# A change to a kernel

A Trainium2 kernel in Tile. Each change is traced through the code before it is run; then its result is given, and at the end why.

## The inputs

From the reference program:

~~~python
D_MODEL = 1024
BATCH = 1
SEQ = 256
DEPTH = 2
N_A = DEPTH // 2
N_B = DEPTH - N_A
CONV_W = 3
N_HEADS = 8
HEAD_DIM = D_MODEL // N_HEADS
BLOCK = 256
TOPK = 3
Q_CHUNK = 32
ROT_DIM = HEAD_DIM // 4
ROPE_THETA = 500000.0
MEM_LEN = 256
MEM_HEADS = 4
MEM_HEAD_DIM = D_MODEL // MEM_HEADS
D_FF = ((8 * D_MODEL + 3 * 256 - 1) // (3 * 256)) * 256
EPS = 1e-6
kernel_name = "yoco_shortconv_moba_hybrid"
_drawn_inputs = setup_inputs
def setup_inputs(seed: int = 0) -> dict:
    key = jax.random.key(seed)
    ks = jax.random.split(key, 24)
    f32 = jnp.float32
    def w(k, shape, fan_in):
        return jax.random.normal(k, shape, f32) * (fan_in ** -0.5)
    def gain(k, shape):
        return 1.0 + 0.02 * jax.random.normal(k, shape, f32)
    x = jax.random.normal(ks[0], (BATCH, SEQ, D_MODEL), f32)
    mem = jax.random.normal(ks[1], (BATCH, MEM_LEN, D_MODEL), f32)
    offset = jax.random.randint(ks[2], (BATCH, 1), 0, 8192, dtype=jnp.int32)
    positions = offset + jnp.arange(SEQ, dtype=jnp.int32)[None, :]
    return {
        "x": x,
        "mem": mem,
        "positions": positions,
        "norm_mix": gain(ks[3], (DEPTH, D_MODEL)),
        "norm_mem": gain(ks[4], (DEPTH, D_MODEL)),
        "norm_memkv": gain(ks[5], (DEPTH, D_MODEL)),
        "norm_ffn": gain(ks[6], (DEPTH, D_MODEL)),
        "norm_final": gain(ks[7], (D_MODEL,)),
        "conv_w_in": w(ks[8], (N_A, D_MODEL, 3 * D_MODEL), D_MODEL),
        "conv_w": w(ks[9], (N_A, CONV_W, D_MODEL), CONV_W),
        "conv_w_out": w(ks[10], (N_A, D_MODEL, D_MODEL), D_MODEL),
        "kv_norm": gain(ks[11], (D_MODEL,)),
        "w_kv": w(ks[12], (D_MODEL, 2 * D_MODEL), D_MODEL),
        "moba_w_q": w(ks[13], (N_B, D_MODEL, D_MODEL), D_MODEL),
        "moba_w_o": w(ks[14], (N_B, D_MODEL, D_MODEL), D_MODEL),
        "mem_w_q": w(ks[15], (DEPTH, D_MODEL, D_MODEL), D_MODEL),
        "mem_w_kv": w(ks[16], (DEPTH, D_MODEL, 2 * D_MODEL), D_MODEL),
        "mem_w_o": w(ks[17], (DEPTH, D_MODEL, D_MODEL), D_MODEL),
        "ffn_w_gu": w(ks[18], (DEPTH, D_MODEL, 2 * D_FF), D_MODEL),
        "ffn_w_down": w(ks[19], (DEPTH, D_FF, D_MODEL), D_FF),
    }
def setup_inputs(seed=0):
    import zlib
    import numpy as np
    out = dict(_drawn_inputs(seed))
    spreads = {}
    factors = {'norm_mem': 8.0, 'norm_memkv': 8.0, 'norm_ffn': 3.506, 'norm_final': 2.867, 'kv_norm': 8.0}
    for name, (base, spread) in spreads.items():
        noise = np.random.default_rng([zlib.crc32(name.encode()), seed]).standard_normal(out[name].shape)
        drawn = base * np.exp(spread * noise) if base else spread * noise
        out[name] = __import__('jax').numpy.asarray(drawn.astype(out[name].dtype))
    for name, factor in factors.items():
        out[name] = (out[name] * factor).astype(out[name].dtype)
    return out
~~~

## The kernel

This version passes the check below. Parts that the changes do not touch are left out, as marked.

~~~python
import math
from contextlib import ExitStack
import numpy as np
import concourse.bass as bass
import concourse.tile as tile
from concourse import mybir
from concourse._compat import with_exitstack
from concourse.masks import make_identity
F32 = mybir.dt.float32
F32R = mybir.dt.float32r
BF16 = mybir.dt.bfloat16
I32 = mybir.dt.int32
AF = mybir.ActivationFunctionType
OP = mybir.AluOpType
AX = mybir.AxisListType
P = 128
D = 1024
KD = D // P
T = 256
NH = 8
MH = 4
ROT = 32
HR = ROT // 2
DFF = 2816
NP = DFF // 256
EPS = 1e-6
MASKED = -1e30
LAG = 3
ROW_PAIRS = 2
RAWS = 5
WBUFS = 10
HALVES = 8
PAIRS = 4
SLACK = 100
COLD = 4700
HOLD = 300
AMPLE = 4
BANKWISE = 5
class Clock:
    COST = {"act": (50, 0.875), "dve": (67, 1.04), "pool": (460, 0.0)}
    def __init__(self):
        self.free = dict(pe=1300.0, act=0.0, dve=0.0, pool=0.0, dma=0.0)
        self.writes = {}
        self.last = 0.0
        self.table = None
    @property
    def now(self):
        return self.free["pe"]
    @staticmethod
    def span(ap):
        if ap.space == bass.MemoryType.PSUM:
            return ap.tensor.name, 0, 0
        return ap.tensor.name, ap.offset, ap.offset + sum(st * (n - 1) for st, n in ap.ap[1:])
    def ready(self, ap):
        name, a, b = self.span(ap)
        return max((t for c, d, t in self.writes.get(name, ()) if c <= b and a <= d), default=0.0)
    def note(self, engine, ns, outs, ins, latency=140):
        if engine == "pe" and self.now < COLD:
            ns *= 2
        start = max([self.free[engine]] + [self.ready(i) for i in ins])
        self.free[engine] = start + ns
        self.last = start + ns + latency
        for o in outs:
            name, a, b = self.span(o)
            kept = [w for w in self.writes.get(name, ()) if not (a <= w[0] and w[1] <= b)]
            self.writes[name] = kept + [(a, b, self.last)]
class Timed:
    def __init__(self, clock, name, engine):
        self.clock, self.name, self.engine = clock, name, engine
    def __getattr__(self, op):
        call = getattr(self.engine, op)
        def issue(out, *args, **kw):
            extra = [kw[k] for k in ("accum_out",) if kw.get(k) is not None]
            ins = [a for a in list(args) + list(kw.values()) if isinstance(a, bass.AP)]
            fixed, each = self.clock.COST[self.name]
            aps = sum(math.prod(a.shape[1:]) == 1 for a in ins)
            wide = max([math.prod(a.shape[1:]) for a in [out] + ins])
            for func in args:
                if func in (AF.Exp, AF.Silu, AF.Sin) and func != self.clock.table:
                    self.clock.table = func
                    fixed += 1280
            self.clock.note(self.name, fixed + each * wide + 80 * aps, [out] + extra,
                            [a for a in ins if not any(a is e for e in extra)])
            return call(out, *args, **kw)
        return issue
class Side:
    def __init__(self, clock, **free):
        self.clock = clock
        self.open = []
        self.free = free
        self.feed = None
    def start(self, gen):
        item = [0.0, gen, False, False, False]
        self.open.append(item)
        self.step(item, self.clock.last)
        return item
    def step(self, item, last=0.0):
# ... lines 98 to 100 left out
        try:
            self.clock.last = last
            pause = next(item[1])
            item[0] = self.clock.last if pause is None else self.clock.now + pause
            item[4] = pause == 0
        except StopIteration:
# ... lines 107 to 109 left out
    def poll(self):
        for item in sorted(self.open, key=lambda i: i[0]):
            if not item[2] and item[0] <= self.clock.now:
                self.step(item)
        soon = any(self.clock.now <= i[0] <= self.clock.now + HOLD for i in self.open)
        self.feed.pump(soon)
    def others(self, item=None):
        for other in list(self.open):
            if other is not item and not other[2]:
                self.step(other)
    def finish(self, item):
        while not item[2]:
            self.step(item)
            if not item[2] and item[4]:
                self.others(item)
    def hold(self, kind):
        while not self.free[kind]:
            yield 0
        self.free[kind] -= 1
    def grab(self, kind):
        while not self.free[kind]:
            self.others()
        self.free[kind] -= 1
    def give(self, kind):
        self.free[kind] += 1
class Feed:
    def __init__(self, clock, items, load, high, low):
        self.clock, self.items, self.load, self.high, self.low = clock, items, load, high, low
        self.loaded = self.highs = self.lows = self.taken = self.freed = 0
        self.raw, self.ready = {}, {}
        self.hooks = {}
        self.limit = 5
    def load_to(self, n):
        while self.loaded < min(n, self.limit, len(self.items)):
            for hook in self.hooks.pop(self.loaded, ()):
                hook()
            self.raw[self.loaded] = self.load(self.items[self.loaded])
            self.loaded += 1
    def next_high(self):
        n = self.highs
        assert n - self.freed < WBUFS
        self.clock.free["act"] = max(self.clock.free["act"], self.clock.now)
        self.load_to(n + 1)
        self.ready[n] = self.high(self.items[n], self.raw[n])
        self.highs += 1
    def next_low(self):
        n = self.lows
        self.low(self.items[n], self.raw.pop(n), *self.ready[n])
        self.lows += 1
        self.load_to(self.lows + RAWS)
    def pump(self, soon):
        if soon and self.lows - self.taken >= AMPLE:
            return
        now, free = self.clock.now, self.clock.free
        n = self.lows
        if n < self.highs and free["dve"] <= now + SLACK and self.clock.ready(self.ready[n][0]) <= now + SLACK:
            self.next_low()
        n = self.highs
        if n < self.loaded and n - self.freed < WBUFS and free["act"] <= now + SLACK:
            if self.clock.ready(self.raw[n]) <= now + SLACK:
                self.next_high()
    def split_next(self):
        self.next_high()
        self.next_low()
    def take(self, name):
        n = self.taken
        assert self.items[n]["name"] == name, (name, self.items[n]["name"])
        self.taken += 1
        while self.highs <= n:
            self.next_high()
        while self.lows <= n:
            self.next_low()
        return self.ready.pop(n)
    def free(self, n=1):
        self.freed += n
class Act:
    def __init__(self, side, units):
        self.side, self.units, self.jobs = side, units, {}
    def parts(self, k, c=slice(None)):
        return [self.units[k // 4][:, k % 4, r, c] for r in range(2)]
    def need(self, k, halves=(0, 1)):
        for h in halves:
            for key in ((h, k // 4), (h, ("head", k // 2))):
                for job in self.jobs.pop(key, ()):
                    self.side.finish(job)
    def add_job(self, h, g, job):
        self.jobs.setdefault((h, g), []).append(job)
@with_exitstack
def yoco_kernel(
    ctx: ExitStack,
    tc: tile.TileContext,
    x, mem, positions, norm_mix, norm_mem, norm_memkv, norm_ffn, norm_final,
    conv_w_in, conv_w, conv_w_out, kv_norm, w_kv, moba_w_q, moba_w_o,
    mem_w_q, mem_w_kv, mem_w_o, ffn_w_gu, ffn_w_down, out,
):
    nc = tc.nc
    inv_freq = [float(np.float32(500000.0 ** (-2.0 * i / ROT))) for i in range(HR)]
    const = ctx.enter_context(tc.tile_pool(name="const", bufs=1))
    raws = ctx.enter_context(tc.tile_pool(name="raws", bufs=RAWS))
    wts = ctx.enter_context(tc.tile_pool(name="wts", bufs=WBUFS))
    acts = ctx.enter_context(tc.tile_pool(name="acts", bufs=8))
    halves = ctx.enter_context(tc.tile_pool(name="halves", bufs=HALVES))
    gains = ctx.enter_context(tc.tile_pool(name="gains", bufs=1))
    small = ctx.enter_context(tc.tile_pool(name="small", bufs=4))
    pairs = ctx.enter_context(tc.tile_pool(name="pairs", bufs=PAIRS))
    feat = ctx.enter_context(tc.tile_pool(name="feat", bufs=2))
    ps_acc = ctx.enter_context(tc.tile_pool(name="ps_acc", bufs=4, space=bass.MemoryType.PSUM))
    ps_gu = ctx.enter_context(tc.tile_pool(name="ps_gu", bufs=2, space=bass.MemoryType.PSUM))
    ps_tp = ctx.enter_context(tc.tile_pool(name="ps_tp", bufs=2, space=bass.MemoryType.PSUM))
    ctx.enter_context(tc.manual_schedule())
    clock = Clock()
    vector, scalar, pool = (Timed(clock, n, e) for n, e in
                            (("dve", nc.vector), ("act", nc.scalar), ("pool", nc.gpsimd)))
    side = Side(clock, tp=2, gu=2, half=HALVES, pair=PAIRS)
    def acc_tile(name):
        return ps_acc.tile([P, 512], F32, tag="acc", name=name)
    def gu_tile(name):
        return ps_gu.tile([P, 2, T], F32, tag="gu", name=name)
    def tp_tile(name):
        return ps_tp.tile([P, 4, P], F32, tag="tp", name=name)
    def half_tile(name, shape=(P, 512)):
        side.grab("half")
        return held_half(name, shape)
    def held_half(name, shape=(P, 512)):
        return halves.tile(list(shape), F32, tag="half", name=name)
    def new_act(name):
        return Act(side, [acts.tile([P, 4, 2, T], F32R, tag="unit", name=f"{name}_{g}") for g in range(2)])
    def unit_f32(name, shape):
        return acts.tile(shape, F32, tag="unit", name=name)
    def tok(h):
        return slice(h * P, (h + 1) * P)
    def bank(b):
        return slice(b * 512, (b + 1) * 512)
    def mm(o, l, r, start, stop, ns):
        nc.tensor.matmul(o, l, r, start=start, stop=stop)
        clock.note("pe", ns, [o], [l, r], 200)
    def transpose(o, i):
        nc.tensor.transpose(o, i, ident[:i.shape[0], :i.shape[0]])
        clock.note("pe", 109, [o], [i], 200)
    def mm3(o, a, b, start, stop):
        ns = 0.4167 * math.prod(b[0].shape[1:]) + 2
        mm(o, a[0], b[1], start, False, ns)
        side.poll()
        mm(o, a[1], b[0], False, False, ns)
        side.poll()
        mm(o, a[0], b[0], False, stop, ns)
    def load(dst, src):
        nc.sync.dma_start(dst, src)
        clock.free["dma"] = max(clock.free["dma"], clock.now + 1100)
        clock.note("dma", 1.43 * math.prod(dst.shape[1:]), [dst], [], 900)
    def row_plan(name, w, c0, gain=None, pieces=1):
        return [dict(name=f"{name}_{k}", src=w[k * P:(k + 1) * P, c0:c0 + D], a=1, b=D,
                     gain=None if gain is None else (gain, k), pieces=pieces if k < 2 else 1) for k in range(KD)]
    def col_plan(name, w, c0):
        return [dict(name=f"{name}_{g}", src=w[g * 512:(g + 1) * 512, c0:c0 + T], a=4, b=T, gain=None, pieces=1)
                for g in range(2)]
    def load_chunk(it):
        raw = raws.tile([P, it["a"], it["b"]], F32, tag="raw", name=f"raw_{it['name']}")
        src = it["src"].rearrange("(a p) n -> p a n", p=P)
        n = it["b"] // it["pieces"]
        for i in range(it["pieces"]):
            load(raw[:, :, i * n:(i + 1) * n], src[:, :, i * n:(i + 1) * n])
        return raw
    def split(hi, lo, src):
        scalar.copy(hi, src)
        vector.tensor_sub(lo, src, hi)
    def chunk_pieces(it):
        n = it["b"] // it["pieces"]
        return [slice(i * n, (i + 1) * n) for i in range(it["pieces"])]
    def split_high(it, raw):
        hi = wts.tile([P, it["a"], it["b"]], F32R, tag="hi", name=f"hi_{it['name']}")
        lo = wts.tile([P, it["a"], it["b"]], F32R, tag="lo", name=f"lo_{it['name']}")
        for c in chunk_pieces(it):
            if it["gain"] is None:
                scalar.copy(hi[:, :, c], raw[:, :, c])
            else:
                scalar.activation(hi[:, :, c], raw[:, :, c], AF.Copy, scale=gain_col(*it["gain"]))
        return hi, lo
    def split_low(it, raw, hi, lo):
        for c in chunk_pieces(it):
            if it["gain"] is None:
                vector.tensor_sub(lo[:, :, c], raw[:, :, c], hi[:, :, c])
            else:
                vector.scalar_tensor_tensor(lo[:, :, c], raw[:, :, c], gain_col(*it["gain"]), hi[:, :, c],
                                            op0=OP.mult, op1=OP.subtract)
    def ffn_steps():
        steps, n = [], 0
        for jp in range(NP):
            steps.append(("gu", jp))
            while jp >= ROW_PAIRS and n < min(jp - 2, NP - LAG):
                steps.append(("down", n))
                n += 1
        return steps, list(range(n, NP))
    def ffn_plan(l):
        steps, last = ffn_steps()
        plan = []
        for kind, jp in steps + [("down", jp) for jp in last]:
            if kind == "gu":
                plan += col_plan(f"wg{l}_{jp}", ffn_w_gu[l], jp * T)
                plan += col_plan(f"wu{l}_{jp}", ffn_w_gu[l], DFF + jp * T)
            else:
                for k in (2 * jp, 2 * jp + 1):
                    plan.append(dict(name=f"wd{l}_{k}", src=ffn_w_down[l][k * P:(k + 1) * P, :], a=1, b=D,
                                     gain=None, pieces=1))
        return plan
    def q_plan(l):
        return [it for jp in range(4) for it in col_plan(f"mq{l}_{jp}", mem_w_q[l], jp * T)]
# ... lines 317 to 325 left out
    plan += q_plan(1) + row_plan("mo1", mem_w_o[1], 0) + ffn_plan(1)
    feed = side.feed = Feed(clock, plan, load_chunk, split_high, split_low)
    def mm_rows(acc, act, k, h, w, b, start, stop):
        act.need(k, (h,))
        mm3(acc, act.parts(k, tok(h)), [r[:, 0, bank(b)] for r in w], start, stop)
        side.poll()
    def mm_cols(acc, act, w, j):
        for k in range(KD):
            act.need(k)
            x_both = act.units[k // 4][:, k % 4].rearrange("p r t -> p (r t)")
            hi, lo = (r[:, k % 4, j * P:(j + 1) * P] for r in w[k // 4])
            mm(acc.rearrange("p r t -> p (r t)"), hi, x_both, k == 0, False, 0.4167 * 2 * T + 2)
            side.poll()
            mm(acc[:, 0, :], lo, act.parts(k)[0], False, k == KD - 1, 0.4167 * T + 2)
            side.poll()
    def col_sum(acc, t):
        scalar.copy(t, acc[:, 1, :])
        yield
        vector.tensor_add(t, t, acc[:, 0, :])
        yield
    STRAIGHT = [(0, k, b) for k in range(KD) for b in range(2)] + \
        [(1, k, b) for k in range(BANKWISE) for b in range(2)] + \
        [(1, k, b) for b in range(2) for k in range(BANKWISE, KD)]
    LATE = [(0, k, b) for k in range(6) for b in range(2)] + [(1, k, b) for k in range(2) for b in range(2)] + \
# ... lines 350 to 352 left out
    def proj_rows(act, name, done, order=STRAIGHT):
        chunks, accs = {}, {}
        for h, k, b in order:
            if (h, b) not in accs:
                accs[h, b] = acc_tile(f"acc_{name}_{h}_{b}")
            if k not in chunks:
                chunks[k] = feed.take(f"{name}_{k}")
            if h == 1 and b == 1:
                feed.free()
            mm_rows(accs[h, b], act, k, h, chunks[k], b, k == 0, k == KD - 1)
            if k == KD - 1:
                done(h, b, accs[h, b])
# ... lines 365 to 381 left out
    def split_steps(hi, lo, pt, kind="tp"):
        scalar.copy(hi, pt)
        yield
        vector.tensor_sub(lo, pt, hi)
        side.give(kind)
        yield
    def square_half(src, ss, b):
        junk = small.tile([P, 512], BF16, tag="junk", name="junk", bufs=2)
        scalar.activation(junk[:, :src.shape[1]], src, AF.Square, accum_out=ss[:, b:b + 1])
    def rstd_from(ss, rs):
        part = small.tile([P, 1], F32, tag="msp", name="msp")
        vector.tensor_scalar(part, ss[:, 0:1], 1.0 / D, EPS, op0=OP.mult, op1=OP.add)
        ms = small.tile([P, 1], F32, tag="ms", name="ms")
        vector.tensor_scalar(ms, ss[:, 1:2], 1.0 / D, part, op0=OP.mult, op1=OP.add)
        pool.tensor_tensor(rs, ms, neg_half, op=OP.pow)
    def load_gain(vec, name):
        g = gains.tile([P, D], F32, tag="gain", name=name)
        load(g, bass.AP(tensor=vec.tensor, offset=vec.offset, ap=[[0, P], [1, D]]))
        return g
    def keep(dst, acc, scale, b):
        if b == 0:
            scalar.activation(dst, acc, AF.Copy, scale=scale)
        else:
            vector.tensor_scalar(dst, acc, scale, None, op0=OP.mult)
    ident = const.tile([P, P], F32, name="ident")
    make_identity(nc, ident)
    neg_half = const.tile([P, 1], F32, name="neg_half")
    nc.gpsimd.memset(neg_half, -0.5)
    ones = const.tile([P, P], F32, name="ones")
    nc.gpsimd.memset(ones, 1.0)
    m_rs = const.tile([P, 2], F32, name="m_rs")
    m_rsb = const.tile([P, T], F32, name="m_rsb")
    g_cols = const.tile([P, 2, 7 * KD], F32, name="g_cols")
    GAINS = {"memkv0": (0, 0), "memkv1": (0, 1), "mem0": (1, 0), "mem1": (1, 1), "kv": (1, 2), "mix1": (1, 3)}
    def gain_col(name, k):
        t, i = GAINS[name]
        return g_cols[:, t, i * KD + k:i * KD + k + 1]
    def load_mem(h):
        ms = []
        for b in range(2):
            m = half_tile(f"m_{h}_{b}")
            load(m, mem[0, tok(h), bank(b)])
            ms.append(m)
        return ms
    def load_rows(n, vecs, name):
        r = half_tile(name)
        at = 0
        for v in vecs:
            v = v.rearrange("a (j p) -> (a j) p", p=P) if len(v.shape) == 2 else v.rearrange("(j p) -> j p", p=P)
            nc.sync.dma_start(r[at:at + v.shape[0], :P], v)
            at += v.shape[0]
        return r[:at, :P]
    m0, m1 = [None, None], [None, None]
    def load_start(b):
        for h, m in enumerate((m0, m1)):
            m[b] = half_tile(f"m_{h}_{b}")
            load(m[b], mem[0, tok(h), bank(b)])
    load_start(0)
    g_rows0 = load_rows(16, [norm_memkv], "g_rows0")
    mT0 = new_act("mT0")
    feed.load_to(2)
    load_start(1)
    feed.load_to(RAWS)
    warm = acc_tile("warm")
    def warm_up(n):
        for _ in range(n):
            transpose(warm[:, :P], ident)
    warm_up(10)
    def cols_from_rows(t, rows):
        pt = tp_tile("pt_g")
        transpose(pt[:, 0, :rows.shape[0]], rows)
        vector.tensor_copy(g_cols[:, t, :rows.shape[0]], pt[:, 0, :rows.shape[0]])
    def start_transpose(i):
        h, g = divmod(i, 2)
        pt = tp_tile("pt_m")
        for j in range(4):
            transpose(pt[:, j, :], (m0, m1)[h][g][:, j * P:(j + 1) * P])
        return pt
    def start_split(i, pt):
        h, g = divmod(i, 2)
        u = mT0.units[g]
        split(u[:, :, 0, tok(h)], u[:, :, 1, tok(h)], pt)
    pt0 = start_transpose(0)
    cols_ps = acc_tile("cols_ps")
    transpose(cols_ps[:, :16], g_rows0)
    side.give("half")
    vector.tensor_copy(g_cols[:, 0, :16], cols_ps[:, :16])
    start_split(0, pt0)
    start_split(2, start_transpose(2))
    feed.split_next()
    warm_up(6)
    def turn_rest():
        for i in (1, 3):
            while clock.ready(m0[1] if i == 1 else m1[1]) > clock.now:
                yield 100
            yield from turn_parts((m0, m1)[i // 2][1], mT0, i // 2, 1)
    rest_job = side.start(turn_rest())
    for h in range(2):
        mT0.add_job(h, 1, rest_job)
    def mem_rstd(ms, h):
        ss = small.tile([P, 2], F32, tag="ss", name="ss")
        for b in range(2):
            square_half(ms[b], ss, b)
        yield
        rstd_from(ss, m_rs[:, h:h + 1])
    def start_rstd():
        yield 9000
        yield from mem_rstd(m0, 0)
        yield
        yield from mem_rstd(m1, 1)
        side.finish(rest_job)
        for _ in range(4):
            side.give("half")
        yield 3000
        yield from side.hold("tp")
        pb = tp_tile("pb_rs")
        for h in range(2):
            diag = small.tile([P, P], F32, tag="diag", name="diag", bufs=1)
            vector.tensor_scalar(diag, ident, m_rs[:, h:h + 1], None, op0=OP.mult)
            yield
            mm(pb[:, h, :], ones, diag, True, True, 218)
            yield
        vector.tensor_copy(m_rsb, pb[:, :2, :].rearrange("p a b -> p (a b)"))
        side.give("tp")
    rstd_job = side.start(start_rstd())
    def mem_keys(name, mT, wait, ready=None):
        kT = Act(side, [])
        accs = [acc_tile(f"acc_{name}_{b}") for b in range(4)]
        def bank_done(b):
            yield wait[b]
            yield from side.hold("half")
            k_sb = held_half("k_sb", (P, 2, T))
            vector.tensor_mul(k_sb, accs[b].rearrange("p (a t) -> p a t", a=2),
                                 m_rsb[:, None, :].to_broadcast([P, 2, T]))
            yield
            u, j0 = kT.units[b // 2], 2 * (b % 2)
            scalar.copy(u[:, j0:j0 + 2, 0, :], k_sb)
            yield
            vector.tensor_sub(u[:, j0:j0 + 2, 1, :], k_sb, u[:, j0:j0 + 2, 0, :])
            side.give("half")
        def step(k, w, j, passes=((0, 0), (0, 1), (1, 0))):
            acc = accs[j // 2][:, (j % 2) * T:(j % 2 + 1) * T]
            mT.need(k)
            x = mT.parts(k)
            for a, b in passes:
                mm(acc, w[a][:, 0, j * P:(j + 1) * P], x[b], k == a == b == 0 and j % 2 == 0,
                   k == KD - 1 and a == 1 and j % 2 == 1, 0.4167 * T + 2)
                side.poll()
        for k in range(KD - 2):
            w = feed.take(f"{name}_{k}")
            if k == 0:
                for j0 in (0, 4):
                    for one in ((0, 0), (0, 1), (1, 0)):
                        for j in range(j0, j0 + 4):
                            step(k, w, j, (one,))
                feed.free()
                continue
            for j in range(KD):
                if j == KD - 1:
                    feed.free()
                step(k, w, j)
        ws = [feed.take(f"{name}_{k}") for k in (KD - 2, KD - 1)]
        for b in range(4):
            for i in range(2):
                for j in (2 * b, 2 * b + 1):
                    step(KD - 2 + i, ws[i], j)
            if ready is not None:
                side.finish(ready)
            if b % 2 == 0:
                kT.units.append(acts.tile([P, 4, 2, T], F32R, tag="unit", name=f"{name}_u{b // 2}"))
            kT.add_job(b % 2, b // 2, side.start(bank_done(b)))
        feed.free(2)
        return kT
    def mem_values(name, mT):
        vs = [acts.tile([P, 2, D], F32R, tag="unit", name=f"{name}_{h}") for h in range(2)]
        def keep_parts(h, b, acc):
            hi, lo = (vs[h][:, r, bank(b)] for r in range(2))
            scalar.activation(hi, acc, AF.Copy, scale=m_rs[:, h:h + 1])
            yield
            vector.scalar_tensor_tensor(lo, acc, m_rs[:, h:h + 1], hi, op0=OP.mult, op1=OP.subtract)
        jobs = []
        proj_rows(mT, name, lambda h, b, acc: jobs.append(side.start(keep_parts(h, b, acc))))
        return vs, jobs
    x_sb = const.tile([P, 2, D], F32, name="x_sb")
    stats, rstd = {}, {}
    def squares(h, b):
        if b == 0:
            stats[h] = small.tile([P, 2], F32, tag="ss", name="ss")
        square_half(x_sb[:, h, bank(b)], stats[h], b)
        if b == 1:
            yield
            rstd[h] = small.tile([P, 1], F32, tag="rs", name="rs")
            rstd_from(stats[h], rstd[h])
            yield
    class Plain:
        def __init__(self, name, gain=None):
            self.act = None
            self.name, self.gain = name, gain
        def fill(self, h, b):
            if self.act is None:
                self.act = new_act(self.name)
            def run():
                yield
                yield from turn_parts(x_sb[:, h, bank(b)], self.act, h, b, self.gain)
                yield from squares(h, b)
            self.act.add_job(h, b, side.start(run()))
    class Normed:
        def __init__(self, name, vec):
            self.act = None
            self.name, self.vec = name, vec
        def load_gain(self):
            self.gain = load_gain(self.vec, f"g_{self.name}")
        def fill(self, h, b):
            if self.act is None:
                self.act = new_act(self.name)
            if b == 0:
                self.first = side.start(self.square_first(h))
            else:
                job = side.start(self.run(h, self.first))
                for g in range(2):
                    self.act.add_job(h, g, job)
        def square_first(self, h):
            yield
            yield from squares(h, 0)
        def run(self, h, first):
            yield
            side.finish(first)
            yield from squares(h, 1)
            hns = []
            for g in range(2):
                yield from side.hold("half")
                hn = held_half("hn")
                vector.scalar_tensor_tensor(hn, x_sb[:, h, bank(g)], rstd[h], self.gain[:, bank(g)],
                                               op0=OP.mult, op1=OP.mult)
                hns.append(hn)
            yield
            for g in range(2):
                yield from turn_parts(hns[g], self.act, h, g)
                side.give("half")
    def residual(into):
        def done(h, b, acc):
            xs = x_sb[:, h, bank(b)]
            vector.tensor_add(xs, xs, acc)
            into.fill(h, b)
        return done
    in_mix = Normed("mix0", norm_mix[0])
    cs = const.tile([P, 2, 2, ROT], F32, name="cs")
    causal = const.tile([P, P], F32, name="causal")
    cw = const.tile([P, 3 * KD], F32, name="cw")
    def tables():
        nc.gpsimd.memset(causal, 0.0)
        nc.gpsimd.affine_select(out=causal, in_=causal, compare_op=OP.is_ge, fill=MASKED, base=0,
                                pattern=[[-1, P]], channel_multiplier=1)
        freq = const.tile([P, HR], F32, name="freq")
        for i in range(HR):
            nc.gpsimd.memset(freq[:, i:i + 1], inv_freq[i])
        g_rows1 = load_rows(32, [norm_mem, kv_norm, norm_mix[1]], "g_rows1")
        cw_rows = load_rows(3 * KD, [conv_w[0]], "cw_rows")
        pos_i = const.tile([P, 2], I32, name="pos_i")
        with nc.allow_non_contiguous_dma(reason="256 positions"):
            nc.sync.dma_start(pos_i, positions[0].rearrange("(h p) -> p h", p=P))
        yield 12000
        yield from side.hold("tp")
        pt = tp_tile("pt_c")
        transpose(pt[:, 0, :32], g_rows1)
        transpose(pt[:, 1, :3 * KD], cw_rows)
        side.give("half")
        side.give("half")
        yield
        vector.tensor_copy(g_cols[:, 1, :32], pt[:, 0, :32])
        vector.tensor_copy(cw, pt[:, 1, :3 * KD])
        side.give("tp")
        yield 25000
        pos_f = const.tile([P, 2], F32, name="pos_f")
        vector.tensor_copy(pos_f, pos_i)
        ang = const.tile([P, 2, HR], F32, name="ang")
        for h in range(2):
            vector.tensor_scalar(ang[:, h, :], freq, pos_f[:, h:h + 1], None, op0=OP.mult)
        turns = const.tile([P, 2, HR], F32, name="turns")
        magic = 1.5 * 2.0 ** 23
        vector.tensor_scalar(turns, ang, 1.0 / (2.0 * math.pi), magic, op0=OP.mult, op1=OP.add)
        yield
        vector.tensor_scalar(turns, turns, magic, None, op0=OP.subtract)
        rest = 2.0 * math.pi
        for bits in (5, 16, 24, 60):
            part = math.floor(rest * 2.0 ** bits) / 2.0 ** bits
            rest -= part
            vector.scalar_tensor_tensor(ang, turns, -part, ang, op0=OP.mult, op1=OP.add)
            yield
        lim = 3.1415925
        vector.tensor_scalar(ang, ang, lim, -lim, op0=OP.min, op1=OP.max)
        yield
        cosang = const.tile([P, 2, HR], F32, name="cosang")
        vector.scalar_tensor_tensor(cosang, ang, -1.0, ang, op0=OP.mult, op1=OP.max)
        vector.tensor_scalar(cosang, cosang, -1.0, math.pi / 2, op0=OP.mult, op1=OP.add)
        yield
        for i in range(2):
            scalar.activation(cs[:, :, 1, i * HR:(i + 1) * HR], ang, AF.Sin)
            scalar.activation(cs[:, :, 0, i * HR:(i + 1) * HR], cosang, AF.Sin)
        yield
    def start_x():
        in_mix.load_gain()
        for h in range(2):
            for b in range(2):
                load(x_sb[:, h, bank(b)], x[0, tok(h), bank(b)])
        def norm_x():
            while clock.ready(x_sb[:, 0, bank(0)]) > clock.now:
                yield 200
            for h in range(2):
                for b in range(2):
                    in_mix.fill(h, b)
                    yield 500
        x_job.append(side.start(norm_x()))
    x_job = []
    feed.hooks[5] = [start_x]
    feed.hooks[12] = [lambda: side.start(tables())]
    feed.limit = len(plan)
    feed.load_to(feed.lows + RAWS)
    memk0 = mem_keys("memk0", mT0, (1, 3000, 6000, 9000), rstd_job)
    def short_conv(act, into):
        yT = new_act("yT")
        def gate_sum(acc, c):
            yield from col_sum(acc, c)
            side.give("gu")
        def conv(j, acc, pieces, jobs):
            z, u = pieces
            yield from col_sum(acc, u)
            side.give("gu")
            side.finish(jobs[0])
            vector.tensor_mul(z, z, u)
            yield
            y = u
            scalar.activation(y, z, AF.Copy, scale=cw[:, 2 * KD + j:2 * KD + j + 1])
            yield
            for i in (1, 2):
                tap = cw[:, (2 - i) * KD + j:(2 - i) * KD + j + 1]
                vector.scalar_tensor_tensor(y[:, i:], z[:, :T - i], tap, y[:, i:], op0=OP.mult, op1=OP.add)
            yield
        def out_gate(j, acc, pieces, jobs):
            b = feat.tile([P, T], F32, tag="f2", name="b_sb")
            yield from col_sum(acc, b)
            side.finish(jobs[1])
            y = pieces[1]
            vector.tensor_mul(y, y, b)
            yield
            u = yT.units[j // 4]
            scalar.copy(u[:, j % 4, 0, :], y)
            yield
            vector.tensor_sub(u[:, j % 4, 1, :], y, u[:, j % 4, 0, :])
            yield
        for jp in range(4):
            wc, wu, wb = ([feed.take(f"{name}_{jp}_{g}") for g in range(2)] for name in ("wc", "wu", "wb"))
            for jj in range(2):
                j = 2 * jp + jj
                pieces = [feat.tile([P, T], F32, tag=f"f{i}", name=f"conv{i}") for i in range(2)]
                jobs = []
                for i, w in enumerate((wc, wu)):
                    side.grab("gu")
                    cu = gu_tile("cu")
                    mm_cols(cu, act, w, jj)
                    if jj:
                        feed.free(2)
                    jobs.append(side.start(gate_sum(cu, pieces[i]) if i == 0 else conv(j, cu, pieces, jobs)))
                pb = acc_tile("pb").rearrange("p (r t) -> p r t", r=2)
                mm_cols(pb, act, wb, jj)
                if jj:
                    feed.free(2)
                job = side.start(out_gate(j, pb, pieces, jobs))
                for h in range(2):
                    yT.add_job(h, j // 4, job)
        proj_rows(yT, "cout", residual(into))
    def softmax(s, p, scale, minus):
        mx = small.tile([P, 2], F32, tag="mx", name="mx")
        vector.tensor_reduce(mx, s, axis=AX.X, op=OP.max)
        nb = small.tile([P, 2], F32, tag="nb", name="nb")
        if isinstance(minus, float):
# ... lines 758 to 761 left out
        sums = small.tile([P, 2], F32, tag="sums", name="sums")
# ... lines 763 to 768 left out
        ri = small.tile([P, 2], F32, tag="ri", name="ri")
# ... lines 770 to 773 left out
    def mem_attention(l, kT, values, src, into):
# ... lines 775 to 777 left out
        sc = small.tile([P, 2, 2], F32, tag="sc", name="sc", bufs=1)
        def scales():
            for h in range(2):
                for i, f in enumerate((1.0 / 16.0, -1.0 / 16.0)):
                    vector.tensor_scalar(sc[:, i, h:h + 1], rstd[h], f, None, op0=OP.mult)
            yield
        def q_part(acc, q, dt):
            t = feat.tile([P, T], F32, tag=f"f{dt}", name="q_sb")
            yield from col_sum(acc, t)
            scalar.copy(q[:, dt, 0, :], t)
            yield
            vector.tensor_sub(q[:, dt, 1, :], t, q[:, dt, 0, :])
            yield
        def attend(n, q, q_jobs):
            yield
            for job in q_jobs:
                while not job[2]:
                    yield 0
            yield from side.hold("gu")
# ... lines 797 to 814 left out
            pT = pairs.tile([P, 2, 2, T], F32R, tag="pair", name="pT")
            yield
            yield from split_steps(pT[:, :, 0, :], pT[:, :, 1, :], pt.rearrange("p (m h) t -> p m (h t)", m=2))
            for job in v_jobs:
                side.finish(job)
            yield from side.hold("tp")
            po = tp_tile("po").rearrange("p (d h) t -> p d (h t)", d=2)
# ... lines 822 to 831 left out
        for jp in range(4):
            w = [feed.take(f"mq{l}_{jp}_{g}") for g in range(2)]
            side.grab("pair")
            q = pairs.tile([P, 2, 2, T], F32R, tag="pair", name="q")
            q_jobs = []
            for dt in range(2):
                acc = acc_tile("q_acc").rearrange("p (r t) -> p r t", r=2)
                mm_cols(acc, act, w, dt)
                if jp == dt == 0:
                    side.start(scales())
                q_jobs.append(side.start(q_part(acc, q, dt)))
            feed.free(2)
            job = side.start(attend(jp, q, q_jobs))
            for h in range(2):
                oT.add_job(h, ("head", jp), job)
        proj_rows(oT, f"mo{l}", residual(into), LATE)
    def swiglu(l, src, done, fine_end=False, at_end=None):
        act = src.act
        guT = Act(side, [])
        def unit_of(j):
            if j // 4 == len(guT.units):
                guT.units.append(acts.tile([P, 4, 2, T], F32R, tag="unit", name=f"guT{l}_{j // 4}"))
            return guT.units[j // 4], j % 4
        def gu_w(jp):
            return [[feed.take(f"{name}{l}_{jp}_{g}") for g in range(2)] for name in ("wg", "wu")]
        def silu(src):
            sg = feat.tile([P, T], F32, tag="f0", name="sg")
            scalar.activation(sg, src, AF.Silu)
            return sg
        def times(sg, up):
            gg = feat.tile([P, T], F32, tag="f1", name="gg")
            vector.tensor_mul(gg, up, sg)
            return gg
# ... lines 865 to 874 left out
            def turn():
                sg = silu(gu[:, 0, :])
                yield
                gg = times(sg, gu[:, 1, :])
                side.give("gu")
                yield
                yield from side.hold("tp")
                pt = tp_tile("pt_g")
                for i in range(2):
                    transpose(pt[:, i, :], gg[:, i * P:(i + 1) * P])
                yield
                yield from split_steps(u[:, j0:j0 + 2, 0, tok(h)], u[:, j0:j0 + 2, 1, tok(h)], pt[:, :2, :])
            guT.add_job(h, jp // 2, side.start(turn()))
        def gate_up(jp):
            w = gu_w(jp)
            for jj in range(2):
                u, j = unit_of(2 * jp + jj)
                pieces = [feat.tile([P, T], F32, tag=f"f{i}", name=f"gu_sb{i}") for i in range(2)]
                gate = None
                for part in range(2):
# ... lines 895 to 897 left out
                    if jj:
                        feed.free(2)
                    if part == 0:
                        gate = side.start(gate_steps(gu, pieces[0]))
# ... lines 902 to 905 left out
        def gate_steps(gu, g):
            yield from col_sum(gu, g)
            side.give("gu")
            scalar.activation(g, g, AF.Silu)
            yield
        def up_steps(gu, pieces, gate, hi, lo):
            yield from col_sum(gu, pieces[1])
            side.give("gu")
            side.finish(gate)
            g, up = pieces
            vector.tensor_mul(up, up, g)
            yield
            scalar.copy(hi, up)
            yield
            vector.tensor_sub(lo, up, hi)
            yield
        def down_w(jp):
            return [feed.take(f"wd{l}_{2 * jp + i}") for i in range(2)]
        def down(jp, w, h, b, acc=None, c=(0, 512), first=0, end=NP - 1):
            for i in range(2):
                k = 2 * jp + i
                guT.need(k, (h,))
                mm3(accs[h][b][:, c[0]:c[1]] if acc is None else acc, guT.parts(k, tok(h)),
                    [r[:, 0, b * 512 + c[0]:b * 512 + c[1]] for r in w[i]],
                    k == 2 * first, k == 2 * end + 1)
                side.poll()
        first = [gu_w(jp) for jp in range(ROW_PAIRS)]
        for h in range(2):
            for jp in range(ROW_PAIRS):
                gate_up_rows(jp, first[jp], h)
                if h == 1:
                    feed.free(4)
        accs = [[acc_tile(f"ff{l}_{h}_{b}") for b in range(2)] for h in range(2)]
        steps, last = ffn_steps()
        for kind, jp in steps[ROW_PAIRS:]:
            if kind == "gu":
                gate_up(jp)
            else:
                w = down_w(jp)
                for h in range(2):
                    for b in range(2):
                        if h == b == 1:
                            feed.free(2)
                        down(jp, w, h, b)
        if at_end is not None:
            at_end()
        ws = {jp: down_w(jp) for jp in last}
        for h in range(2):
            for b in range(2):
# ... lines 955 to 966 left out
                else:
                    for jp in last:
                        if h == b == 1:
                            feed.free(2)
                        down(jp, ws[jp], h, b)
                    done(h, b, accs[h][b])
    def moba(src, into):
# ... lines 974 to 979 left out
        def turned(dst, key):
            def turn(h, b, acc, r):
# ... lines 982 to 984 left out
                t = small.tile([P, 2, 4, ROT], F32, tag="rope", name="rope", bufs=1)
                for i in range(2):
                    vector.tensor_mul(t[:, i], v[:, :, :ROT], cs[:, h, i:i + 1, :].to_broadcast([P, 4, ROT]))
                vector.tensor_sub(v[:, :, :HR], t[:, 0, :, :HR], t[:, 1, :, HR:])
                vector.tensor_add(v[:, :, HR:ROT], t[:, 0, :, HR:], t[:, 1, :, :HR])
                yield
                yield from side.hold("tp")
# ... lines 992 to 1002 left out
            def done(h, b, acc):
                turning[key, h, b] = side.start(turn(h, b, acc, half_tile("r")))
            return done
        def attend(h, hp, oT):
            m = (h + 1) * P
            for hh in range(h + 1):
                for key in "qk":
                    side.finish(turning[key, hh, hp // 2])
            yield from side.hold("gu")
            s = gu_tile("s1")
# ... lines 1013 to 1032 left out
            yield
            while any((hh, hp // 2) not in v_jobs for hh in range(h + 1)):
                yield 200
            yield from side.hold("tp")
# ... lines 1037 to 1049 left out
        def mem_bank(g):
            mT1.units.append(acts.tile([P, 4, 2, T], F32R, tag="unit", name=f"mT1_{g}"))
            def turn_mem(h):
                yield 2000 * h
                yield from turn_parts(m_rows[h][g], mT1, h, g)
                side.give("half")
            for h in range(2):
                mT1.add_job(h, g, side.start(turn_mem(h)))
        mem_bank(0)
        oT = new_act("oT_moba")
        def attend_all():
            yield 1500
            for h in range(2):
                for hp in range(4):
                    attending[h, hp] = side.start(attend(h, hp, oT))
                    yield 4000
        every = side.start(attend_all())
        v_jobs = {}
        def keep_v(h, b, acc):
            keep(v_sb[:, h, bank(b)], acc, rstd[h], b)
            v_jobs[h, b] = True
        proj_rows(act, "v1", keep_v)
        mem_bank(1)
        memk1 = mem_keys("memk1", mT1, (1, 1, 3000, 6000))
        side.finish(every)
        for job in attending.values():
            side.finish(job)
        proj_rows(oT, "o1", residual(into))
        return memk1, mT1
    fin = {}
    def finish(h, b, acc, c=(0, 512)):
        g = fin["gain"]
        cols = slice(b * 512 + c[0], b * 512 + c[1])
        end = cols.stop == D
        xs = x_sb[:, h, cols]
        vector.tensor_add(xs, xs, acc)
        junk = small.tile([P, 512], BF16, tag="junk", name="junk", bufs=2)
        sq = small.tile([P, 1], F32, tag="sq", name="sq")
        scalar.activation(junk[:, :xs.shape[1]], xs, AF.Square, accum_out=sq)
        ms = small.tile([P, 1], F32, tag="ms", name="ms")
        vector.tensor_scalar(ms, sq, 1.0 / D, EPS if b == 0 else fin["ms"], op0=OP.mult, op1=OP.add)
        fin["ms"] = ms
        if b == 0:
            fin["y"] = half_tile("y0")
            vector.tensor_mul(fin["y"], xs, g[:, cols])
        if end:
            rs = small.tile([P, 1], F32, tag="rs", name="rs")
            pool.tensor_tensor(rs, ms, neg_half, op=OP.pow)
            y0 = fin["y"]
            scalar.activation(y0, y0, AF.Copy, scale=rs)
            nc.scalar.dma_start(out[0, tok(h), bank(0)], y0)
            y1 = half_tile("y1")
            vector.scalar_tensor_tensor(y1, x_sb[:, h, bank(1)], rs, g[:, bank(1)], op0=OP.mult, op1=OP.mult)
            nc.sync.dma_start(out[0, tok(h), bank(1)], y1)
    in_mem0, in_mem1, in_moba = Plain("mem0", "mem0"), Plain("mem1", "mem1"), Plain("moba")
    in_ffn0, in_ffn1 = Normed("ffn0", norm_ffn[0]), Normed("ffn1", norm_ffn[1])
    side.finish(x_job[0])
    short_conv(in_mix.act, in_mem0)
    memv0 = mem_values("memv0", mT0)
    mem_attention(0, memk0, memv0, in_mem0, in_ffn0)
    swiglu(0, in_ffn0, residual(in_moba))
    memk1, mT1 = moba(in_moba, in_mem1)
    memv1 = mem_values("memv1", mT1)
    mem_attention(1, memk1, memv1, in_mem1, in_ffn1)
    swiglu(1, in_ffn1, finish, fine_end=True, at_end=lambda: fin.update(gain=load_gain(norm_final, "g_final")))
_INS = ["x", "mem", "positions", "norm_mix", "norm_mem", "norm_memkv", "norm_ffn", "norm_final",
        "conv_w_in", "conv_w", "conv_w_out", "kv_norm", "w_kv", "moba_w_q", "moba_w_o",
        "mem_w_q", "mem_w_kv", "mem_w_o", "ffn_w_gu", "ffn_w_down"]
def kernel(**inputs):
    import concourse.bacc as bacc
    from concourse.bass_utils import run_bass_kernel_spmd
    nc = bacc.Bacc("TRN2", target_bir_lowering=False, num_devices=1, dynamic_dma_scratch_size=1024)
    arrays, args = {}, []
    for name in _INS:
        a = np.ascontiguousarray(inputs[name])
        arrays[f"in_{name}_dram"] = a
        args.append(nc.dram_tensor(f"in_{name}_dram", a.shape, mybir.dt.from_np(a.dtype), kind="ExternalInput").ap())
    args.append(nc.dram_tensor("out_dram", (1, T, D), F32, kind="ExternalOutput").ap())
    with tile.TileContext(nc) as tc:
        yoco_kernel(tc, *args)
    r = run_bass_kernel_spmd(nc, [arrays], core_ids=[0])
    return r.results[0]["out_dram"]
~~~

## The check

Each version is built for the chip and then run in the instruction-level simulator with its race detector on. The run must end, and the outputs must be finite and agree with the reference within bounds. A version can fail by a data race, a semaphore race, a deadlock, NaN or inf, wrong values, a read of memory that it has not written, or a refusal by the build. The simulator fills memory that was never written with NaN and refuses most reads of bytes that still belong to an earlier tile. Tile gives a tile its slot at its first write; tiles of one tag take their slots in the order in which the code first writes them, while other ready work may be reordered; a deadlock over slots is found when the kernel is built.

## Change 1, to the kernel above

~~~diff
--- before.py
+++ after.py
@@ -428,7 +428,7 @@
         at = 0
         for v in vecs:
             v = v.rearrange("a (j p) -> (a j) p", p=P) if len(v.shape) == 2 else v.rearrange("(j p) -> j p", p=P)
-            nc.sync.dma_start(r[at:at + v.shape[0], :P], v)
+            load(r[at:at + v.shape[0], :P], v)
             at += v.shape[0]
         return r[:at, :P]
     m0, m1 = [None, None], [None, None]
@@ -632,15 +632,10 @@
         nc.gpsimd.memset(causal, 0.0)
         nc.gpsimd.affine_select(out=causal, in_=causal, compare_op=OP.is_ge, fill=MASKED, base=0,
                                 pattern=[[-1, P]], channel_multiplier=1)
-        freq = const.tile([P, HR], F32, name="freq")
-        for i in range(HR):
-            nc.gpsimd.memset(freq[:, i:i + 1], inv_freq[i])
         g_rows1 = load_rows(32, [norm_mem, kv_norm, norm_mix[1]], "g_rows1")
         cw_rows = load_rows(3 * KD, [conv_w[0]], "cw_rows")
-        pos_i = const.tile([P, 2], I32, name="pos_i")
-        with nc.allow_non_contiguous_dma(reason="256 positions"):
-            nc.sync.dma_start(pos_i, positions[0].rearrange("(h p) -> p h", p=P))
-        yield 12000
+        while max(clock.ready(g_rows1), clock.ready(cw_rows)) > clock.now:
+            yield 500
         yield from side.hold("tp")
         pt = tp_tile("pt_c")
         transpose(pt[:, 0, :32], g_rows1)
@@ -651,7 +646,15 @@
         vector.tensor_copy(g_cols[:, 1, :32], pt[:, 0, :32])
         vector.tensor_copy(cw, pt[:, 1, :3 * KD])
         side.give("tp")
-        yield 25000
+        yield
+    def angles():
+        freq = const.tile([P, HR], F32, name="freq")
+        for i in range(HR):
+            nc.gpsimd.memset(freq[:, i:i + 1], inv_freq[i])
+        pos_i = const.tile([P, 2], I32, name="pos_i")
+        with nc.allow_non_contiguous_dma(reason="256 positions"):
+            nc.sync.dma_start(pos_i, positions[0].rearrange("(h p) -> p h", p=P))
+        yield 15000
         pos_f = const.tile([P, 2], F32, name="pos_f")
         vector.tensor_copy(pos_f, pos_i)
         ang = const.tile([P, 2, HR], F32, name="ang")
@@ -694,7 +697,7 @@
         x_job.append(side.start(norm_x()))
     x_job = []
     feed.hooks[5] = [start_x]
-    feed.hooks[12] = [lambda: side.start(tables())]
+    feed.hooks[14] = [lambda: x_job.append(side.start(tables()))]
     feed.limit = len(plan)
     feed.load_to(feed.lows + RAWS)
     memk0 = mem_keys("memk0", mT0, (1, 3000, 6000, 9000), rstd_job)
@@ -709,6 +712,7 @@
             side.give("gu")
             side.finish(jobs[0])
             vector.tensor_mul(z, z, u)
+            side.finish(x_job[1])
             yield
             y = u
             scalar.activation(y, z, AF.Copy, scale=cw[:, 2 * KD + j:2 * KD + j + 1])
@@ -1103,6 +1107,7 @@
             nc.sync.dma_start(out[0, tok(h), bank(1)], y1)
     in_mem0, in_mem1, in_moba = Plain("mem0", "mem0"), Plain("mem1", "mem1"), Plain("moba")
     in_ffn0, in_ffn1 = Normed("ffn0", norm_ffn[0]), Normed("ffn1", norm_ffn[1])
+    side.start(angles())
     side.finish(x_job[0])
     short_conv(in_mix.act, in_mem0)
     memv0 = mem_values("memv0", mT0)
~~~

### Trace

1. The diff, hunk by hunk.
- `load_rows`: `nc.sync.dma_start(r[at:...])` becomes `load(...)`. Same DMA and half tile, plus a `clock.note("dma", ...)`.
- `tables`: `freq` and `pos_i` leave. `yield 12000` becomes a `while max(clock.ready(g_rows1), clock.ready(cw_rows)) > clock.now: yield 500`.
- `yield 25000` becomes `yield`, ending `tables`. A new generator `angles` takes `freq`, `pos_i`, `yield 15000` and the rest, writing `cs`.
- Hook key 12 becomes 14, and the `tables` item goes into `x_job`.
- `conv` gains `side.finish(x_job[1])` after its `tensor_mul`.
- `side.start(angles())` is added before `side.finish(x_job[0])`.

2. `load` in `load_rows`. `load` is defined before `load_rows`, and the destination is a [8 or 16 or 24, 128] slice of a half tile. `dst.shape[1:]` is (128), so the model cost is 1.43*128 = 183 ns plus 900 ns latency. The emitted instruction is unchanged. If `ap.offset` includes the starting partition, `ready(g_rows1)` sees only the piece at row 0. That makes an estimate early by a few hundred ns. The clock adds no waits on the chip; Tile derives the waits from the tile accesses. Harmless.

3. Does `x_job[1]` exist, and is it `tables`? `hooks[5]` runs `start_x`, which appends `norm_x` as index 0. `hooks[14]` fires in `load_to` when `loaded` is 14, later than 5, and appends index 1. The order of takes fixes the plan: `memk0_0..7` are items 0 to 7, then `wc` 8-9, `wu` 10-11, `wb` 12-13, since `take` asserts the name. Item 14 is loaded once `lows + 5 >= 15`, so at `lows` = 10. `short_conv` takes all six chunks of `jp` = 0 before any `conv` starts, so `lows` is at least 14 and `load_to(19)` has run. Index 1 is there.

4. Can `tables`' start re-enter badly? Its first stage calls `half_tile` twice, which may loop in `grab` through `others()`. No `conv` item can exist then (step 3), so nobody reads `x_job[1]` mid-append. `others()` would also meet the `tables` item itself while it runs. The guard would sit in `step`'s left-out lines; the item carries a spare flag. The old hook made the same nested call, as does `start_rstd` through `side.finish(rest_job)`, whose transposes wait on tp. Can the half tiles run out for ever? Four are held by `m0` and `m1` until `start_rstd` gives them; `bank_done` and `Normed.run` return theirs when stepped. `others()` steps them all, and `start_rstd` needs none of the kind it returns.

5. Is a spin possible at `side.finish(x_job[1])`? `finish` steps one item repeatedly. A `yield 500` sets `item[4]` false, so `others` is not called, and `clock.now`, which is PE time, does not move. If the loads are not yet ready by the model clock, the build never ends. This needs numbers.

6. The earliest moment of that call. `conv` starts after `mm_cols` for `wc` and for `wu`; each takes 8*(215+109) = 2.6 us of PE. Then come `col_sum`'s copy (about 0.2 + 0.41 us) and its add (about 0.47 us) before the third resume, if it is polled normally. PE had to wait for the low part of chunk 11, since `note` starts at `ready(ins)`.

Let D11 be the end of chunk 11's DMA. The raw is ready at D11+0.9, high takes about 0.95+0.14, low 1.13+0.14, so low 11 is ready at about D11+3.3. Four more k trips take 1.3 us, and the steps of `col_sum` about 1.1 us. The call is at about D11+5.6.

7. When the row loads are ready. They follow chunks 12 and 13 on the model DMA: 2*1.46 us, then four loads at 0.18 us, plus 0.9 us. That gives D11+4.6 where the DMA is continuous, a microsecond before the call.

Where issue is late instead: `tables` starts when low 9 is issued, at time T. In the worst forced case chunk 13 is issued at that same T, and the rows are ready near T+1.1+1.46+0.73+0.9 = T+4.2. PE runs at least 5.2 us of `wc` and `wu` after T. Typically `pump` reaches `lows` = 10 during `memk0`, whose PE work alone is 64 passes of about 326 ns, near 21 us, and the mix norm's transposes follow. Step 6's figure shrinks if something forces `conv` early: a `grab("gu")` in the next `jj` trip comes after `wb`'s matmuls too, and `out_gate` forces it only after `wb`. So the spin is not met, although the margin is of order 1 us in the tightest arrangement.

8. After the loop, `hold("tp")` yields 0, so `item[4]` is true and `others(item)` advances the tp holders. `conv` holds no tp, having given its gu before. `turn_parts` is left out, but its tp use already sits under `side.finish` in the kernel. No cycle is visible.

9. Is `cw` written before it is read? `tables` emits `vector.tensor_copy(cw, ...)` before it ends, and `conv` now finishes it before `scale=cw[...]`. That is stricter than the old 12000 ns. `g_cols[:, 1]` is read under `mem0`, `mem1`, `kv` and `mix1`; the first is `in_mem0`, filled in `cout`'s residual after all `conv` jobs. Closed by that `finish`.

10. Is `cs` complete before `turn` in `moba` reads it? No line finishes `angles`, which starts after `mem_keys`. It pauses 15000 ns and then resumes about ten times, each when `clock.last` passes, through `side.poll` on each matmul. Between lie the short conv, `memv0`, a memory attention and all of `swiglu(0)`. That FFN alone is 11 pairs with more than 100 us of PE. `angles` grabs nothing, so it cannot stall. All of `cs` is emitted long before the read.

11. Names inside `angles`. `freq` and `pos_i` are allocated and written there, with `freq` memset in all 16 columns before `ang` reads it. `inv_freq`, `cs` and `positions` are enclosing names. `causal` stays in `tables`. The const pool holds the same tiles, so space does not grow. The shared scalar table is a matter of loads placed by the compiler, as the Trainium skill's page "ScalarE: Activation LUTs" states.

12. PSUM: `pt_c` keeps its tp count and its give after both copies, and Tile releases its bank only after the reads. No new engine pair on one bank arises beyond Tile's tracking.

13. Weighing. Nothing is certain to fail. The riskiest new line is `side.finish(x_job[1])` with the `yield 500` loop under it, closed by the PE time of `mm_cols(cu, act, w, jj)` for `wc` and `wu`, which outlasts the row loads. A hang at build would be the failure if that margin were wrong. The forecast is a pass.

Verdict before the run: it passes the check (chance of passing: 86 in 100).

### Result

The version passed the check.

## Why change 1 passed

A near version read memory that it had not written, or went out of bounds:

~~~text
RuntimeError: Attempt to read data for sbuf tensor cw_172 (id: 29) accessed memory that's uninitialized
~~~

From that version to this one (the hunks that bear on the fault; 4 others are left out):

~~~diff
--- before.py
+++ after.py
@@ -633,13 +633,8 @@
         nc.gpsimd.affine_select(out=causal, in_=causal, compare_op=OP.is_ge, fill=MASKED, base=0,
                                 pattern=[[-1, P]], channel_multiplier=1)
-        freq = const.tile([P, HR], F32, name="freq")
-        for i in range(HR):
-            nc.gpsimd.memset(freq[:, i:i + 1], inv_freq[i])
         g_rows1 = load_rows(32, [norm_mem, kv_norm, norm_mix[1]], "g_rows1")
         cw_rows = load_rows(3 * KD, [conv_w[0]], "cw_rows")
-        pos_i = const.tile([P, 2], I32, name="pos_i")
-        with nc.allow_non_contiguous_dma(reason="256 positions"):
-            nc.sync.dma_start(pos_i, positions[0].rearrange("(h p) -> p h", p=P))
-        yield 12000
+        while max(clock.ready(g_rows1), clock.ready(cw_rows)) > clock.now:
+            yield 500
         yield from side.hold("tp")
         pt = tp_tile("pt_c")
@@ -694,6 +697,6 @@
         x_job.append(side.start(norm_x()))
     x_job = []
-    feed.hooks[6] = [start_x]
-    feed.hooks[15] = [lambda: side.start(tables())]
+    feed.hooks[5] = [start_x]
+    feed.hooks[14] = [lambda: x_job.append(side.start(tables()))]
     feed.limit = len(plan)
     feed.load_to(feed.lows + RAWS)
@@ -710,4 +713,5 @@
             side.finish(jobs[0])
             vector.tensor_mul(z, z, u)
+            side.finish(x_job[1])
             yield
             y = u
~~~

The place that could break most easily is the first read of `cw`, `scale=cw[:, 2 * KD + j:2 * KD + j + 1]` in `conv`. Its only writer is `vector.tensor_copy(cw, pt[:, 1, :3 * KD])`, emitted by the side job `tables`. The scheduling is manual, and Tile takes dependencies from the accesses traced so far, so a read emitted before its write has nothing to wait for. The message is that of a read of unwritten memory.

The near version started `tables` from `feed.hooks[15]`, dropped the job handle, and paused `yield 12000` in modelled PE time before transposing the rows. No line tied `conv` to it. A first `conv` can reach the read after about 5.2 us of `wc` and `wu` matmuls, plus its `col_sum`. The run stopped on uninitialized `cw_172`; the reading instruction is not named, but that activation is likely the first.

Here the handle is `x_job[1]`, and `side.finish(x_job[1])` emits all of `tables`, both copies included, before the scale read. The hook at 14 has fired by then, because `short_conv` takes chunks 8 to 13 first. The `clock.ready` loop ended in this build. The original kernel had only hook 12 and its 12000 ns pause, which was timing alone. The simulator's pass shows nothing about the chip.

The trace in hindsight. The forecast was right. Step 9 decided it: it places the `cw` copy before `conv`'s read through the new `finish`, with step 3 showing that the handle exists.

Step 6 is false in "The call is at about D11+5.6". `wb` is taken before any `mm_cols`, so the splits of chunks 12 and 13 are queued ahead of `col_sum`. Low 13 ends near D11+6.05, the add of `gate_sum` follows it on the same engine, and the add of `conv` is ready near D11+6.9. Step 7's "a microsecond before the call" is therefore about 2.3 us against D11+4.6.

Step 3 inferred the plan order from the takes, since part of the plan is left out. Steps 4 and 8 lean on left-out lines of `step` and `turn_parts`. The pass settles the feared spin at `yield 500` and the timing of `cs` for this build.

To carry over. When a side job that writes a shared table is started later or paced by modelled time, check that a `finish` on its handle precedes the first emitted read. Check also that the handle exists by then and that no loop inside the job needs a clock which `finish` does not advance.
